# A change to a kernel

A Trainium2 kernel in Tile for eight cores. Each change is traced through the code before it is run; then its result is given, and at the end why.

## The inputs

From the reference program:

~~~python
D_MODEL = 2048
BATCH = 1
SEQ = 256
DEPTH = 1
CHUNK = 64
H_A = 8
DK_A = 128
DV_A = 128
D_A = H_A * DK_A
H_B = 8
DH_B = 128
D_B = H_B * DH_B
N_PAST_CHUNKS = 8
BAND = N_PAST_CHUNKS + 1
REL_FUTURE = CHUNK - 1
REL_PAST = 2 * CHUNK - 1
N_REL = REL_FUTURE + REL_PAST + 1
D_FF = -(-8 * D_MODEL // (3 * 256)) * 256
N_IN = 4 * D_A + 3 * D_B + 2 * D_MODEL
EPS = 1e-6
kernel_name = "hybrid_hgrn2_chunkattn_gated_block"
_drawn_inputs = setup_float32
def setup_float32(seed: int = 0) -> dict:
    key = jax.random.key(0)
    ks = jax.random.split(key, 16)
    f32 = jnp.float32
    def nrm(k, shape, scale):
        return jax.random.normal(k, shape, f32) * scale
    return {
        "x": nrm(ks[0], (BATCH, SEQ, D_MODEL), 1.0),
        "w_in": nrm(ks[1], (DEPTH, D_MODEL, N_IN), D_MODEL ** -0.5),
        "b_gate": nrm(ks[2], (DEPTH, 2 * D_MODEL), 0.02),
        "norm_mix": 1.0 + nrm(ks[3], (DEPTH, D_MODEL), 0.02),
        "norm_ffn": 1.0 + nrm(ks[4], (DEPTH, D_MODEL), 0.02),
        "hgrn_lb_logits": nrm(ks[5], (DEPTH + 1, D_A), 0.5),
        "hgrn_out_gain": 1.0 + nrm(ks[6], (DEPTH, D_A), 0.02),
        "q_gain": 1.0 + nrm(ks[7], (DEPTH, DH_B), 0.02),
        "k_gain": 1.0 + nrm(ks[8], (DEPTH, DH_B), 0.02),
        "rel_bias": nrm(ks[9], (DEPTH, H_B, N_REL), 0.1),
        "w_proj_a": nrm(ks[10], (DEPTH, D_A, D_MODEL), D_A ** -0.5),
        "w_proj_b": nrm(ks[11], (DEPTH, D_B, D_MODEL), D_B ** -0.5),
        "w_out": nrm(ks[12], (DEPTH, D_MODEL, D_MODEL), D_MODEL ** -0.5),
        "w_ffn_in": nrm(ks[13], (DEPTH, D_MODEL, 2 * D_FF), D_MODEL ** -0.5),
        "w_ffn_out": nrm(ks[14], (DEPTH, D_FF, D_MODEL), D_FF ** -0.5),
    }
def setup_float32(seed=0):
    import zlib
    import numpy as np
    out = dict(_drawn_inputs(seed))
    spreads = {}
    factors = {'b_gate': 8.0,
     'norm_mix': 5.508,
     'norm_ffn': 16.623,
     'hgrn_lb_logits': 2.881,
     'hgrn_out_gain': 7.943,
     'q_gain': 8.0,
     'k_gain': 8.0,
     'rel_bias': 24.472}
    for name, (base, spread) in spreads.items():
        noise = np.random.default_rng([zlib.crc32(name.encode()), seed]).standard_normal(out[name].shape)
        drawn = base * np.exp(spread * noise) if base else spread * noise
        out[name] = __import__('jax').numpy.asarray(drawn.astype(out[name].dtype))
    for name, factor in factors.items():
        out[name] = (out[name] * factor).astype(out[name].dtype)
    return out
def setup_inputs():
    return {k: jnp.asarray(v).astype(jnp.bfloat16) for k, v in setup_float32(0).items()}
~~~

## The kernel

This version passes the check below.

~~~python
import numpy as np
import ml_dtypes
from concourse import bass, mybir
ACT = mybir.ActivationFunctionType
OP = mybir.AluOpType
BF = mybir.dt.bfloat16
F32 = mybir.dt.float32
I32 = mybir.dt.int32
AX = mybir.AxisListType
GROUPS = [list(range(8))]
EIGHT = ("core_a", "core_b", "hbm")
EPS = 1e-6
D = 2048
KT = 16
FH = 704
SYNC = mybir.DependencyInfo(mybir.DependencyClass.Sync, mybir.DependencyReason.DATA)
LEVELS = (128, 64, 32, 16, 8, 4, 2, 1)
C_ID, C_J, C_MASK, C_BLK = 0, 128, 256, 448
def input_shard_spec():
    return {
        "norm_ffn": (None, EIGHT),
        "hgrn_lb_logits": (None, EIGHT),
        "hgrn_out_gain": (None, EIGHT),
        "rel_bias": (None, EIGHT, None),
        "w_proj_a": (None, None, EIGHT),
        "w_proj_b": (None, None, EIGHT),
        "w_out": (None, None, EIGHT),
        "w_ffn_out": (None, None, EIGHT),
    }
def _constants():
    c = np.zeros((128, 576), np.float32)
    c[:, C_ID : C_ID + 128] = np.eye(128)
    c[:, C_J : C_J + 128] = np.eye(128)[::-1]
    s = (np.arange(128) % 32)[:, None]
    t = np.arange(32)[None, :]
    for j, b in enumerate((16, 8, 4, 2, 1)):
        ok = (s // (2 * b) == t // (2 * b)) & (s % (2 * b) < b) & (t % (2 * b) >= b)
        c[:, C_MASK + 32 * j : C_MASK + 32 * j + 32] = ok
    c[:, C_MASK + 160 : C_MASK + 192] = s == t
    c[:, C_BLK : C_BLK + 128] = (np.arange(128)[:, None] // 32) == (np.arange(128)[None, :] // 32)
    return c.astype(ml_dtypes.bfloat16)
def kernel(tc, ins, outs):
    nc = tc.nc
    V, S, P, T, Q = nc.vector, nc.scalar, nc.gpsimd, nc.tensor, nc.sync
    out = outs[0]
    consts = nc.inline_tensor(_constants(), name="consts_tab")
    relx = nc.dram_tensor("relx", [384], BF)
    with (
        tc.sbuf_pool(name="sb", bufs=1) as sb,
        tc.psum_pool(name="psA", bufs=4) as psA,
        tc.psum_pool(name="psB", bufs=4) as psB,
        tc.manual_schedule(engines={mybir.EngineType.PE, mybir.EngineType.SP, mybir.EngineType.DVE, mybir.EngineType.Activation, mybir.EngineType.Pool}),
    ):
        def bank(pool=psA):
            return pool.tile([128, 512], F32, name="bank", tag="bank")
        def bankb():
            return bank(psB)
        def tl(shape, dt, name, tag=None):
            return sb.tile(shape, dt, name=name, tag=tag or name)
        cst = tl([128, 576], BF, "cst")
        zid = tl([128, 384], BF, "zid")
        ones = tl([128, 1], BF, "ones")
        ident = cst[:, C_ID : C_ID + 128]
        anti = cst[:, C_J : C_J + 128]
        mask = cst[:, C_MASK : C_MASK + 192]
        blk = cst[:, C_BLK : C_BLK + 128]
        w_fq = tl([128, 2, KT, 128], BF, "w_fq", "s_fq")
        w_qk = tl([128, KT, 256], BF, "w_qk", "s_b")
        w_v = tl([128, KT, 128], BF, "w_v")
        w_ig = tl([128, KT, 256], BF, "w_ig", "s_ig")
        w_g = tl([128, KT, 512], BF, "w_g", "s_g")
        w_pa = tl([128, 8, 256], BF, "w_pa")
        w_pb = tl([128, 8, 256], BF, "w_pb")
        w_o = tl([128, KT, 256], BF, "w_o")
        w_fhi = tl([128, KT, 2, 320], BF, "w_fhi")
        w_half = tl([128, KT, 2, 64], BF, "w_half", "s_half")
        w_flo = tl([128, KT, 2, 384], BF, "w_flo")
        x_own = tl([128, 2, 256], BF, "x_own")
        x_sb = tl([128, 2, D], BF, "x_sb", "s_x")
        hT = tl([128, KT, 256], BF, "hT", "s_h")
        rmix = tl([16, 128], BF, "rmix")
        rows = tl([16, 128], BF, "rows")
        gmix = tl([128, 16], F32, "gmix")
        cols = tl([128, 16], F32, "cols")
        onesf = tl([128, 256], F32, "onesf")
        mhalf = tl([128, 4], F32, "mhalf")
        V.memset(rows[:], 0.0)
        V.memset(mhalf[:], -0.5)
        V.memset(onesf[:], 1.0)
        V.memset(ones[:], 1.0)
        V.memset(zid[:], 0.0)
        def rpow(dst, src):
            P.tensor_tensor(dst, src, mhalf[:, 0 : src.shape[-1]], OP.pow)
        snd = [[tl([128, 8, 128], BF, f"snd{i}{h}") for h in range(2)] for i in range(2)]
        for t in snd:
            for h in range(2):
                V.memset(t[h][:], 0.0)
        order = []
        depth = [4]
        def load(dst, src, after=None):
            n = depth[0]
            i = Q.dma_start(out=dst, in_=src).ins
            for dep in ([order[-n].name] if len(order) >= n else []) + ([after.name] if after else []):
                tc.add_manual_dep(i, dep, SYNC, reason="load order")
            order.append(i)
            return i
        Q.dma_start(out=rmix[:], in_=ins["norm_mix"][0, :].rearrange("(k p) -> k p", p=128))
        Q.dma_start(out=cst[:, 0:128], in_=consts[:, 0:128])
        xv = ins["x"][0].rearrange("(h p) d -> p h d", p=128)
        for c in range(2):
            load(x_sb[:, :, 512 * c : 512 * c + 512], xv[:, :, 512 * c : 512 * c + 512])
        tc.keep_in_program_order(S.preload_act_table_set("exp_and_others"))
        P.dma_start(out=rows[6:8], in_=ins["hgrn_lb_logits"][:, :])
        P.dma_start(out=rows[8:9], in_=ins["q_gain"][:, :])
        P.dma_start(out=rows[9:10], in_=ins["k_gain"][:, :])
        P.dma_start(out=rows[0:2], in_=ins["norm_ffn"][0, :].rearrange("(k p) -> k p", p=128))
        pid_q = nc.sync.partition_id()
        pid_p = nc.gpsimd.partition_id()
        pid_s = nc.scalar.partition_id()
        pid_v = nc.vector.partition_id()
        rel_row = tl([1, 384], BF, "rel_row")
        gain_bc = tl([128, 128], BF, "gain_bc")
        for j in range(2):
            P.dma_start(
                out=rows[2 + 2 * j : 4 + 2 * j],
                in_=ins["b_gate"][0, bass.ds(pid_p * 256 + D * j, 256)].rearrange("(k p) -> k p", p=128),
            )
        P.dma_start(out=rel_row[:, 64:255], in_=ins["rel_bias"][0, :, :])
        P.dma_start(out=cst[:, 128:576], in_=consts[:, 128:576])
        P.dma_start(out=gain_bc[:], in_=ins["hgrn_out_gain"][0, :].partition_broadcast(128))
        wi = ins["w_in"][0].rearrange("(k p) n -> p k n", p=128)
        def load_x(c):
            load(x_sb[:, :, 512 * c : 512 * c + 512], xv[:, :, 512 * c : 512 * c + 512])
        def load_qk(ks):
            for k in ks:
                load(w_qk[:, k : k + 4], wi[:, k : k + 4, bass.ds(pid_q * 256 + 4096, 256)])
        def load_heads(dst, ty):
            for k in range(0, KT, 4):
                load(dst[:, k : k + 4], wi[:, k : k + 4, bass.ds(pid_q * 128 + 1024 * ty, 128)])
        def load_ig(ks, after=None):
            for k in ks:
                load(w_ig[:, k : k + 4], wi[:, k : k + 4, bass.ds(pid_q * 256 + 2048, 256)], after)
                after = None
        def load_gates(j, ks, after=None):
            for k in ks:
                load(
                    w_g[:, k : k + 4, 256 * j : 256 * j + 256],
                    wi[:, k : k + 4, bass.ds(pid_q * 256 + 7168 + D * j, 256)],
                    after,
                )
                after = None
        K4 = range(0, KT, 4)
        load_qk(K4[:1])
        load_x(2)
        load_x(3)
        load_qk(K4[1:])
        load_heads(w_fq[:, 0], 1)
        load_ig(K4[:2])
        def load_proj():
            for w, nm in ((w_pb, "w_proj_b"), (w_pa, "w_proj_a")):
                for k in range(0, 8, 4):
                    load(w[:, k : k + 4], ins[nm][0].rearrange("(k p) n -> p k n", p=128)[:, k : k + 4])
        def load_out(after):
            for k in range(0, KT, 4):
                load(w_o[:, k : k + 4], ins["w_out"][0].rearrange("(k p) n -> p k n", p=128)[:, k : k + 4], after if k == 0 else None)
        wf = ins["w_ffn_in"][0].rearrange("(r e p) n -> p e r n", e=2, p=128)
        def load_ffn(hi, ks, after):
            t, c0, w = (w_fhi, 384, 320) if hi else (w_flo, 0, 384)
            n = ks.step
            for k in ks:
                for u in range(2):
                    load(t[:, k : k + n, u], wf[:, k // 8, k % 8 : k % 8 + n, bass.ds(pid_q * FH + 5632 * u + c0, w)], after)
                    after = None
        def warm(n):
            p = bank()
            for _ in range(n):
                T.matmul(p[:, 0:384], zid[:, 0:128], zid[:], start=True, stop=True)
        warm(6)
        pc = bankb()
        T.matmul(pc[:, 0:16], rmix[:], ident[0:16, 0:16], start=True, stop=True)
        V.tensor_copy(gmix[:], pc[:, 0:16])
        warm(2)
        ss8 = tl([128, 2, 5], F32, "ss8")
        V.memset(ss8[:, :, 4:5], EPS)
        ss = tl([128, 2], F32, "ss")
        rstd = tl([128, 2], F32, "rstd")
        junk = tl([128, D], BF, "junk", "s_E")
        diag = tl([128, 256], F32, "diag")
        R = tl([128, 256], F32, "R")
        hbg = tl([128, 4], F32, "hbg")
        lb = tl([128, 8], F32, "lb")
        qk = tl([128, 1], F32, "qk")
        G = tl([128, 256], BF, "G")
        c1, c2, c4, nc4 = (lb[:, i : i + 1] for i in (2, 3, 4, 5))
        pqk = [bank() for _ in range(2)]
        def project_qk(ks):
            for k in ks:
                for h in range(2):
                    T.matmul(pqk[h][:, 0:256], hT[:, k, 128 * h : 128 * h + 128], w_qk[:, k], start=k == 0, stop=k == KT - 1)
        def transpose(c):
            for h in range(2):
                pt = bankb()
                for j in range(4):
                    k = 4 * c + j
                    T.matmul(pt[:, 128 * j : 128 * j + 128], x_sb[:, h, 128 * k : 128 * k + 128], ident, start=True, stop=True)
                hs = slice(128 * h, 128 * h + 128)
                V.tensor_tensor(
                    hT[:, 4 * c : 4 * c + 4, hs],
                    pt[:].rearrange("p (k t) -> p k t", k=4),
                    gmix[:, 4 * c : 4 * c + 4].unsqueeze(2).to_broadcast([128, 4, 128]),
                    OP.mult,
                )
            for h in range(2):
                S.activation(junk[:, 512 * c : 512 * c + 512], x_sb[:, h, 512 * c : 512 * c + 512], ACT.Square, scale=D**-0.5, accum_out=ss8[:, h, c : c + 1])
        transpose(0)
        transpose(1)
        project_qk(range(0, 4))
        transpose(2)
        transpose(3)
        project_qk(range(4, KT))
        V.reduce_sum(ss[:], ss8[:], axis=AX.X)
        V.tensor_copy(zid[:, 128:256], ident)
        trow = tl([1, 128], BF, "trow")
        srow = tl([1, 128], BF, "srow")
        V.memset(trow[:], 0.0)
        V.memset(trow[:, 0:64], 1.0)
        V.memset(srow[:], 0.0)
        V.memset(srow[:, 64:128], -1e30)
        V.tensor_copy(rel_row[:, 0:64], rel_row[:, 64:65].to_broadcast([1, 64]))
        V.tensor_copy(rel_row[:, 255:384], rel_row[:, 254:255].to_broadcast([1, 129]))
        rpow(rstd[:], ss[:])
        for h in range(2):
            V.tensor_scalar(diag[:, 128 * h : 128 * h + 128], ident, rstd[:, h : h + 1], None, OP.mult)
        P.dma_start(out=relx[:].rearrange("(o n) -> o n", o=1), in_=rel_row[:])
        def tables():
            T.matmul(pc[:, 16:32], rows[:], ident[0:16, 0:16], start=True, stop=True)
            V.tensor_copy(cols[:], pc[:, 16:32])
            V.tensor_tensor(lb[:, 0:1], cols[:, 7:8], cols[:, 6:7], OP.subtract)
            S.activation(lb[:, 0:1], lb[:, 0:1], ACT.Exp)
            V.tensor_tensor(qk[:], cols[:, 8:9], cols[:, 9:10], OP.mult)
            V.tensor_scalar(hbg[:], cols[:, 2:6], 0.5, None, OP.mult)
            V.tensor_scalar(lb[:, 0:1], lb[:, 0:1], 1.0, None, OP.add)
            V.tensor_scalar(qk[:], qk[:], 128.0**-0.5, None, OP.mult)
            V.reciprocal(lb[:, 1:2], lb[:, 0:1])
            V.tensor_scalar(lb[:, 2:3], lb[:, 1:2], 0.5, 0.5, OP.mult, OP.add)
            V.tensor_scalar(lb[:, 3:4], lb[:, 1:2], -0.5, 0.5, OP.mult, OP.add)
            V.tensor_scalar(lb[:, 4:5], lb[:, 1:2], -0.25, 0.25, OP.mult, OP.add)
            V.tensor_scalar(lb[:, 5:6], lb[:, 1:2], 0.25, -0.25, OP.mult, OP.add)
        def scale_rows():
            pR = bankb()
            for h in range(2):
                w = slice(128 * h, 128 * h + 128)
                T.matmul(pR[:, w], onesf[:, 0:128], diag[:, w], start=True, stop=True)
            S.copy(R[:], pR[:, 0:256])
        xf = tl([128, 256], F32, "xf")
        th = tl([128, 256], F32, "th")
        thq = tl([128, 256], F32, "thq")
        lf = tl([128, 256], F32, "lf")
        b = tl([128, 256], F32, "b")
        k_ = tl([128, 256], BF, "k_")
        q_ = tl([128, 256], BF, "q_")
        d = tl([128, 8, 256], F32, "d", "s_x")
        E_ = tl([128, 8, 256], BF, "E", "s_E")
        qke = tl([128, 16, 256], BF, "qke", "s_qk")
        qe, ke = qke[:, 0:8], qke[:, 8:16]
        natB = tl([128, 2, 256], BF, "natB")
        natI = tl([128, 2, 256], BF, "natI")
        natV = tl([128, 256], BF, "natV")
        xq = tl([128, 256], F32, "xq")
        def sides(ap, B):
            v = ap.rearrange("p (n w) -> p n w", w=2 * B)
            return v[:, :, 0:B], v[:, :, B : 2 * B]
        def level_diff(ls, p1, p2):
            for l in ls:
                B = LEVELS[l]
                bl, br = sides(b[:], B)
                dl, dr = sides(d[:, l], B)
                mid = bl[:, :, B - 1 : B].to_broadcast([128, 128 // B, B])
                (P if B in p1 else V).tensor_tensor(dl, mid, bl, OP.subtract)
                (P if B in p2 else V).tensor_tensor(dr, br, mid, OP.subtract)
        def level_mult(l0, l1):
            n = l1 - l0
            V.tensor_tensor(ke[:, l0:l1], E_[:, l0:l1], k_[:].unsqueeze(1).to_broadcast([128, n, 256]), OP.mult)
            V.tensor_tensor(qe[:, l0:l1], E_[:, l0:l1], q_[:].unsqueeze(1).to_broadcast([128, n, 256]), OP.mult)
        def project(w):
            p = [bank() for _ in range(2)]
            n = w.shape[-1]
            for k in range(KT):
                for h in range(2):
                    T.matmul(p[h][:, 0:n], hT[:, k, 128 * h : 128 * h + 128], w[:, k], start=k == 0, stop=k == KT - 1)
                if k % 4 == 3 and k < KT - 1:
                    yield
            result["nat"] = p
        def hgrn_front():
            V.tensor_tensor(xf[:], pf[:, 0:256], R[:], OP.mult)
            S.activation(th[:], xf[:], ACT.Tanh, scale=0.5)
            S.preload_act_table_set("natural_log_exp_and_others")
            S.activation(lf[:], th[:], ACT.Ln, bias=c1, scale=c2)
            S.preload_act_table_set("exp_and_others")
            V.tensor_scalar(k_[:], th[:], nc4, c4, OP.mult, OP.add)
        def hgrn_scan():
            V.tensor_tensor_scan(b[:], onesf[:], lf[:], 0.0, OP.mult, OP.add)
            level_diff(range(0, 3), (32,), (32,))
        def hgrn_q():
            V.tensor_tensor(xq[:], pq[:, 0:256], R[:], OP.mult)
            S.activation(thq[:], xq[:], ACT.Tanh, scale=0.5)
        def hgrn_exp(l0, l1):
            S.activation(E_[:, l0:l1], d[:, l0:l1], ACT.Exp)
        def hgrn_mid():
            for l, B in enumerate(LEVELS[:3]):
                el, er = sides(E_[:, l], B)
                V.tensor_tensor(sides(ke[:, l], B)[0], el, sides(k_[:], B)[0], OP.mult)
                V.tensor_tensor(sides(qe[:, l], B)[1], er, sides(q_[:], B)[1], OP.mult)
            level_mult(3, 6)
        anchors = {}
        kk = tl([128, 4, 129], F32, "kk")
        V.memset(kk[:, :, 128:129], EPS)
        result = {}
        def attention():
            s4 = tl([128, 4], F32, "s4")
            r4 = tl([128, 4], F32, "r4")
            nb = natB[:].rearrange("p z (h c) -> p (z h) c", h=2)
            V.scalar_tensor_tensor(kk[:, :, 0:128], nb, 1.0 / 128, nb, OP.mult, OP.mult)
            V.reduce_sum(s4[:], kk[:], axis=AX.X)
            rpow(r4[:], s4[:])
            yield
            qn = tl([128, 4, 128], BF, "qn")
            pt = bankb()
            for c in (2, 3, 0, 1):
                V.tensor_scalar(qn[:, c], natB[:, c // 2, 128 * (c % 2) : 128 * (c % 2) + 128], r4[:, c : c + 1], None, OP.mult)
            for c in (2, 3, 0, 1):
                T.matmul(pt[:, 128 * c : 128 * c + 128], qn[:, c], ident, start=True, stop=True)
            yield
            qT = tl([128, 256], BF, "qT")
            kT = tl([128, 256], BF, "kT")
            S.copy(kT[:], pt[:, 256:512])
            S.activation(qT[:], pt[:, 0:256], ACT.Copy, scale=qk[:])
            yield
            sc = bankb()
            for h, j in ((0, 0), (1, 0), (1, 1)):
                o = sc[:, 128 * (h + j) : 128 * (h + j) + 128]
                T.matmul(o, G[:, 0:128] if j == h else G[:, 128:256], anti, start=True, stop=False)
                if j == h:
                    T.matmul(o, trow[:], srow[:], start=False, stop=False)
                T.matmul(o, qT[:, 128 * h : 128 * h + 128], kT[:, 128 * j : 128 * j + 128], start=False, stop=True)
            yield
            mx = tl([128, 2], F32, "mx")
            sm = tl([128, 2], F32, "sm")
            pr = [tl([128, 128 + 128 * h], BF, f"pr{h}") for h in range(2)]
            ws = [slice(0, 128), slice(128, 384)]
            for h in range(2):
                V.reduce_max(mx[:, h : h + 1], sc[:, ws[h]], axis=AX.X)
            V.tensor_scalar(mx[:], mx[:], -1.0, None, OP.mult)
            for h in range(2):
                S.activation(pr[h][:], sc[:, ws[h]], ACT.Exp, bias=mx[:, h : h + 1], accum_out=sm[:, h : h + 1])
            yield
            V.reciprocal(sm[:], sm[:])
            for h in range(2):
                V.tensor_scalar(pr[h][:], pr[h][:], sm[:, h : h + 1], None, OP.mult)
            pp = bankb()
            for c in range(3):
                T.matmul(pp[:, 128 * c : 128 * c + 128], pr[0][:] if c == 0 else pr[1][:, 128 * c - 128 : 128 * c], ident, start=True, stop=True)
            pT = tl([128, 384], BF, "pT")
            S.copy(pT[:], pp[:, 0:384])
            yield
            po = bankb()
            T.matmul(po[:, 0:128], natV[:, 0:128], pT[:, 0:128], start=True, stop=True)
            T.matmul(po[:, 128:256], natV[:, 0:128], pT[:, 128:256], start=True, stop=False)
            T.matmul(po[:, 128:256], natV[:, 128:256], pT[:, 256:384], start=False, stop=True)
            ys = tl([128, 256], BF, "ysB")
            S.activation(ys[:], po[:, 0:256], ACT.Copy, scale=0.5)
            gather(yB[:], ys[:])
        sc_a = bankb()
        V.memset(sc_a[:, 0:256], 0.0)
        def hgrn_scores():
            sc = sc_a
            sd = bankb()
            T.matmul(sc[:, 256:384], ke[:, 0, 0:128], qe[:, 0, 128:256], start=True, stop=True)
            for h in range(2):
                t0 = 128 * h
                T.matmul(sc[0:64, t0 + 64 : t0 + 128], ke[:, 1, t0 : t0 + 64], qe[:, 1, t0 + 64 : t0 + 128], start=True, stop=True)
                for m in range(2):
                    s0 = t0 + 64 * m
                    T.matmul(sc[64 * m : 64 * m + 32, s0 + 32 : s0 + 64], ke[:, 2, s0 : s0 + 32], qe[:, 2, s0 + 32 : s0 + 64], start=True, stop=True)
            for h in range(2):
                for m in range(4):
                    w = slice(128 * h + 32 * m, 128 * h + 32 * m + 32)
                    for j in range(6):
                        kk = ke[:, 3 + j, w] if j < 5 else k_[:, w]
                        qq = qe[:, 3 + j, w] if j < 5 else q_[:, w]
                        c = 192 * h + 32 * j
                        T.matmul(sd[32 * m : 32 * m + 32, c : c + 32], kk, qq, start=True, stop=True)
            xT = tl([128, 128], BF, "xT")
            S.copy(xT[:], sc[:, 256:384])
            yield
            mk = tl([128, 2, 6, 32], F32, "mk")
            V.tensor_tensor(
                mk[:],
                sd[:, 0:384].rearrange("p (h j t) -> p h j t", h=2, j=6),
                mask.rearrange("p (j t) -> p j t", j=6).unsqueeze(1).to_broadcast([128, 2, 6, 32]),
                OP.mult,
            )
            red = tl([128, 2, 32], F32, "red")
            V.reduce_sum(red[:], mk[:].rearrange("p h j t -> p h t j"), axis=AX.X)
            yield
            ex = tl([128, 2, 4, 32], F32, "ex")
            for h in range(2):
                V.tensor_tensor(ex[:, h], red[:, h].unsqueeze(1).to_broadcast([128, 4, 32]), blk.rearrange("p (m t) -> p m t", m=4), OP.mult)
            sT = tl([128, 2, 128], BF, "sT")
            V.tensor_tensor(sT[:], ex[:].rearrange("p h m t -> p h (m t)"), sc[:, 0:256].rearrange("p (h t) -> p h t", h=2), OP.add)
            result["xT"], result["sT"] = xT, sT
        def hgrn_out():
            xT, sT = result["xT"], result["sT"]
            po = po_a
            T.matmul(po[:, 0:128], sT[:, 0], natI[:, 0, 0:128], start=True, stop=True)
            T.matmul(po[:, 256:384], xT[:], natI[:, 0, 0:128], start=True, stop=False)
            T.matmul(po[:, 256:384], sT[:, 1], natI[:, 0, 128:256], start=False, stop=True)
            so = tl([128, 4], F32, "so")
            jk = tl([128, 129], BF, "jk2")
            ya = tl([128, 2, 128], BF, "ya")
            for h in range(2):
                S.activation(jk[:], po[:, 256 * h : 256 * h + 129], ACT.Square, scale=128**-0.5, accum_out=so[:, h : h + 1])
            rpow(so[:, 2:4], so[:, 0:2])
            yield
            gg = result["gg"]
            py = bankb()
            for h in range(2):
                V.scalar_tensor_tensor(ya[:, h], po[:, 256 * h : 256 * h + 128], so[:, 2 + h : 3 + h], gg[:, h], OP.mult, OP.mult)
                T.matmul(py[:, 128 * h : 128 * h + 128], ya[:, h], ident, start=True, stop=True)
            for h in range(2):
                ys = tl([128, 128], BF, f"ysA{h}")
                S.activation(ys[:], py[:, 128 * h : 128 * h + 128], ACT.Copy, scale=0.25)
                gather(yA[:, :, 128 * h : 128 * h + 128], ys[:])
        def gate_a():
            gg = tl([128, 2, 128], F32, "gg")
            gv = natI[:, 1].rearrange("p (h c) -> p h c", h=2)
            S.activation(gg[:], gv, ACT.Tanh, scale=0.5)
            V.scalar_tensor_tensor(gg[:], gg[:], 1.0, gv, OP.add, OP.mult)
            V.tensor_tensor(gg[:], gg[:], gain_bc[:].unsqueeze(1).to_broadcast([128, 2, 128]), OP.mult)
            result["gg"] = gg
        eg = tl([128, 4, 256], F32, "eg")
        pgs = {}
        def gate_mm(c, part):
            if part == 0:
                pgs[c] = bank()
            for k in range(8 * part, 8 * part + 8):
                T.matmul(pgs[c][:, 0:256], w_g[:, k, 128 * c : 128 * c + 128], hT[:, k], start=k == 0, stop=k == KT - 1)
        def gate_ev(c):
            xg = tl([128, 256], F32, f"xg{c}", ("xf", "th")[c % 2])
            V.tensor_tensor(xg[:], pgs[c][:, 0:256], R[:], OP.mult)
            S.activation(eg[:, c], xg[:], ACT.Tanh, bias=hbg[:, c : c + 1], scale=0.5)
        def run(gen, n):
            for _ in range(n):
                next(gen, None)
        rcv = [tl([128, 2, 8, 128], BF, "rcv_qk", "s_half"), tl([128, 2, 8, 128], BF, "rcv_ig", "s_y")]
        pig = project(w_ig)
        att, scores = attention(), hgrn_scores()
        with tc.collective(replica_groups=GROUPS, shared_outs=[t[:, h] for t in rcv for h in range(2)], sems=4) as cc0:
            sems0 = list(cc0.sems)
            def swap(i, p):
                pv = [t[:, 0:256].rearrange("p (a c) -> p a c", a=2) for t in p]
                S.activation(snd[i][0][:, bass.ds((pid_s % 4) * 2, 2)], pv[0], ACT.Copy, scale=rstd[:, 0:1])
                anchors[f"s{i}"] = V.tensor_scalar(snd[i][1][:, bass.ds((pid_v % 4) * 2, 2)], pv[1], rstd[:, 1:2], None, OP.mult).ins
                for h in range(2):
                    sem = sems0.pop(0)
                    inc = cc0.remote_dma_broadcast_einops(rcv[i][:, h], snd[i][h][:], remote_sem=sem, rearrange="R p S f -> S p R f")
                    cc0.wait_inc(sem, inc, acquire=[rcv[i][:, h]])
            def unpack(i, dst):
                for z in range(2):
                    V.tensor_copy(
                        dst[:, z].rearrange("p (h o f) -> p h o f", h=2, o=1),
                        rcv[i][:].rearrange("p h (z s) f -> p h z s f", z=2)[:, :, z, bass.ds(pid_v // 2, 1)],
                    )
            swap(0, pqk)
            P.tensor_copy(x_own[:], x_sb[:, :, bass.ds(pid_p * 256, 256)])
            P.dma_start(out=G[:], in_=bass.AP(relx, 0, [[1, 128], [1, 256]]))
            load_ig(K4[2:], anchors["s0"])
            load_heads(w_fq[:, 1], 0)
            load_heads(w_v, 6)
            load_gates(0, K4)
            tables()
            pf = bank()
            for k in range(KT):
                T.matmul(pf[:, 0:256], w_fq[:, 0, k], hT[:, k], start=k == 0, stop=k == KT - 1)
                if k == 7:
                    scale_rows()
            hgrn_front()
            unpack(0, natB)
            run(att, 1)
            hgrn_scan()
            run(pig, 3)
            run(att, 1)
            run(pig, 1)
            run(att, 1)
            swap(1, result["nat"])
            load_gates(1, K4)
            load_proj()
            load_out(None)
            hgrn_exp(0, 3)
            level_diff(range(3, 8), (16, 4), (8, 2))
            pq = bank()
            for k in range(KT):
                T.matmul(pq[:, 0:256], w_fq[:, 1, k], hT[:, k], start=k == 0, stop=k == KT - 1)
                if k == 7:
                    run(att, 1)
            run(att, 1)
            hgrn_exp(3, 6)
            hgrn_q()
            hgrn_exp(6, 8)
            pv = [bank() for _ in range(2)]
            for k in range(KT):
                for h in range(2):
                    T.matmul(pv[h][:, 0:128], hT[:, k, 128 * h : 128 * h + 128], w_v[:, k], start=k == 0, stop=k == KT - 1)
                if k == 7:
                    run(att, 1)
            for h in range(2):
                S.activation(natV[:, 128 * h : 128 * h + 128], pv[h][:, 0:128], ACT.Copy, scale=rstd[:, h : h + 1])
            V.scalar_tensor_tensor(q_[:], thq[:], 1.0, xq[:], OP.add, OP.mult)
            hgrn_mid()
            level_mult(6, 8)
            gate_mm(0, 0)
            run(scores, 1)
            unpack(1, natI)
            run(scores, 1)
            gate_mm(0, 1)
            gate_mm(1, 0)
            run(scores, 1)
            gate_mm(1, 1)
        po_a = bankb()
        for h in range(2):
            V.memset(po_a[:, 256 * h + 128 : 256 * h + 129], (EPS * 128) ** 0.5)
        yA = tl([128, 8, 256], BF, "yA", "s_y")
        yB = tl([128, 8, 256], BF, "yB", "s_yB")
        mAll = [tl([128, 2, 8, 128], BF, f"mAll{h}", ("s_E", "s_x")[h]) for h in range(2)]
        gAll = tl([128, 2, 8, 256], BF, "gAll", "s_qk")
        sAll = tl([8, 256], F32, "sAll")
        x1b = [tl([128, 2, 128], BF, f"x1b{h}") for h in range(2)]
        def proj(h, c):
            w = slice(128 * h, 128 * h + 128)
            pm = bank()
            for i, wt, y in ((1, w_pb, yB), (0, w_pa, yA)):
                o = pm[:, 128 * i : 128 * i + 128]
                for k in range(8):
                    T.matmul(o, wt[:, k, 128 * c : 128 * c + 128], y[:, k, w], start=k == 0, stop=k == 7)
            m2 = tl([128, 2, 128], F32, f"m2{c}")
            V.scalar_tensor_tensor(m2[:], eg[:, c::2, w], 1.0, pm[:, 0:256].rearrange("p (i t) -> p i t", i=2), OP.add, OP.mult)
            ms = tl([128, 128], BF, f"ms{h}{c}")
            anchors[f"m{h}{c}"] = V.tensor_tensor(ms[:], m2[:, 0], m2[:, 1], OP.add).ins
            return ms
        w2lo = tl([128, 8, 3, 256], BF, "w2lo", "s_b")
        w2hi = tl([128, 8, 2, 256], BF, "w2hi", "s_fq")
        w2h = tl([128, 4, 256], BF, "w2h", "s_ig")
        shared = [yB[:], sAll[:], yA[:, :, 0:128], yA[:, :, 128:256]]
        shared += [m[:, c] for m in mAll for c in range(2)]
        shared += [gAll[:, c, :, 128 * h : 128 * h + 128] for h in range(2) for c in range(2)]
        with tc.collective(replica_groups=GROUPS, shared_outs=shared, sems=12) as cc:
            sems = list(cc.sems)
            def gather(dst, src, pat="R p f -> S p R f"):
                sem = sems.pop(0)
                inc = cc.remote_dma_broadcast_einops(dst, src, remote_sem=sem, repeat=pat)
                cc.wait_inc(sem, inc, acquire=[dst])
            PAT3 = "R p c f -> S p R c f"
            out_a = hgrn_out()
            run(att, 1)
            run(out_a, 1)
            gate_a()
            gate_mm(2, 0)
            gate_ev(0)
            gate_ev(1)
            gate_mm(2, 1)
            run(out_a, 1)
            gate_ev(2)
            gate_mm(3, 0)
            gate_mm(3, 1)
            gate_ev(3)
            load_ffn(True, K4[:1], None)
            for h in range(2):
                for c in range(2):
                    gather(mAll[h][:, c], proj(h, c)[:])
            load_ffn(True, K4[1:2], anchors["m01"])
            def wout(h):
                gx = tl([128, 2, 128], BF, f"gx{h}")
                px = []
                for e in range(2):
                    px.append(bank())
                    o = px[e][:, 0:128]
                    T.matmul(o, x_own[:, h, 128 * e : 128 * e + 128], ident, start=True, stop=False)
                    for c in range(2):
                        for r in range(8):
                            T.matmul(o, w_o[:, 2 * r + c, 128 * e : 128 * e + 128], mAll[h][:, c, r], start=False, stop=c * r == 7)
                    anchors[f"g{h}"] = V.tensor_scalar(gx[:, e], o, cols[:, e : e + 1], None, OP.mult).ins
                    gather(gAll[:, e, :, 128 * h : 128 * h + 128], gx[:, e])
                return px
            def norm_out(h, px):
                sq = tl([128, 2, 128], BF, f"sq{h}")
                for e in range(2):
                    S.activation(sq[:, e], px[e][:, 0:128], ACT.Square)
                    V.tensor_copy(x1b[h][:, e], px[e][:, 0:128])
                for e in range(2):
                    T.matmul(pq[0:1, 128 * h : 128 * h + 128], ones[:, 0:1], sq[:, e], start=e == 0, stop=e == 1)
            pxs = [wout(h) for h in range(2)]
            pq = bankb()
            for h in range(2):
                norm_out(h, pxs[h])
            sr = tl([1, 256], F32, "sr")
            S.copy(sr[:], pq[0:1, 0:256])
            gather(sAll[:], sr[:], "R p f -> S (R p) f")
            load_ffn(True, K4[2:], anchors["g1"])
            load_ffn(False, K4, None)
            w2d = ins["w_ffn_out"][0].rearrange("(r f) n -> r f n", r=8)
            for f in range(2):
                for q in range(0, 8, 4):
                    load(w2hi[:, q : q + 4, f], w2d[q : q + 4, 384 + 128 * f : 512 + 128 * f].rearrange("r p n -> p r n"))
            for q in range(2):
                load(w2h[64 * q : 64 * q + 64], w2d.rearrange("(a z) f n -> z f a n", z=2)[q, 640:704])
            for f in range(3):
                for q in range(0, 8, 4):
                    load(w2lo[:, q : q + 4, f], w2d[q : q + 4, 128 * f : 128 + 128 * f].rearrange("r p n -> p r n"))
        aHi = tl([128, 8, 2, 256], BF, "aHi", "s_h")
        aLo = tl([128, 8, 3, 256], BF, "aLo", "s_g")
        aH = tl([128, 8, 256], BF, "aH", "s_y")
        fAll = [tl([128, 8, 256], BF, f"fAll{i}", t) for i, t in enumerate(("s_x", "s_yB"))]
        shared2 = [aH[0:64], aHi[:], aLo[:, :, 0:2], aLo[:, :, 2], fAll[0][:], fAll[1][:, :, 0:128], fAll[1][:, :, 128:256]]
        with tc.collective(replica_groups=GROUPS, shared_outs=shared2, sems=7) as cc:
            sems = list(cc.sems)
            rb = tl([128, 256], F32, "rb")
            s2 = tl([128, 4], F32, "s2")
            diag2 = tl([128, 256], F32, "diag2", "diag")
            def scale_a():
                pq = bankb()
                for h in range(2):
                    T.matmul(pq[:, h : h + 1], sAll[:, 128 * h : 128 * h + 128], onesf[0:8, 0:1], start=True, stop=True)
                V.tensor_scalar(s2[:, 0:2], pq[:, 0:2], 1.0 / D, EPS, OP.mult, OP.add)
                rpow(s2[:, 2:4], s2[:, 0:2])
                for h in range(2):
                    V.tensor_scalar(diag2[:, 128 * h : 128 * h + 128], ident, s2[:, 2 + h : 3 + h], None, OP.mult)
            def scale_b():
                pb = bankb()
                T.matmul(pb[:, 0:256], onesf[:, 0:128], diag2[:], start=True, stop=True)
                S.copy(rb[:], pb[:, 0:256])
            def ffn_hi():
                pg = [[bank(), bank()], [bank(), bank()], [bankb(), None]]
                for k in range(0, KT, 2):
                    S.copy(w_half[:, k : k + 2], w_fhi[:, k : k + 2, :, 256:320])
                for k in range(KT):
                    if k == 6:
                        scale_a()
                    if k == 13:
                        scale_b()
                    for j in range(3):
                        for u in range(2):
                            if j < 2:
                                w = w_fhi[:, k, u, 128 * j : 128 * j + 128]
                            elif u == 0:
                                w = w_half[:, k].rearrange("p u c -> p (u c)")
                            else:
                                continue
                            T.matmul(pg[j][u][:, 0:256], w, gAll[:, k // 8, k % 8], start=k == 0, stop=k == KT - 1)
                return pg
            def ffn_lo(j):
                pgu = [bankb(), bankb()] if j % 2 == 0 else [bank(), bank()]
                for u in range(2):
                    for k in range(KT):
                        T.matmul(pgu[u][:, 0:256], w_flo[:, k, u, 128 * j : 128 * j + 128], gAll[:, k // 8, k % 8], start=k == 0, stop=k == KT - 1)
                return pgu
            def glu(dst, gv, uv, n):
                z = tl([128, 256], F32, "z")
                V.tensor_tensor(z[0:n], gv, rb[0:n], OP.mult)
                ez = tl([128, 256], F32, "ez")
                S.activation(ez[0:n], z[0:n], ACT.Tanh, scale=0.5)
                zu = tl([128, 256], F32, "zu")
                V.scalar_tensor_tensor(zu[0:n], uv, 0.5, rb[0:n], OP.mult, OP.mult)
                V.tensor_tensor(zu[0:n], zu[0:n], z[0:n], OP.mult)
                V.scalar_tensor_tensor(dst, ez[0:n], 1.0, zu[0:n], OP.add, OP.mult)
            pg = ffn_hi()
            tH = pg[2][0]
            u5 = tl([64, 256], F32, "u5")
            S.copy(u5[:], tH[64:128, 0:256])
            actH = tl([64, 256], BF, "actH")
            glu(actH[:], tH[0:64, 0:256], u5[:], 64)
            gather(aH[0:64], actH[:])
            actHi = tl([128, 2, 256], BF, "actHi")
            actLo = tl([128, 3, 256], BF, "actLo")
            lo = [ffn_lo(0)]
            for j in range(2):
                glu(actHi[:, j], pg[j][0][:, 0:256], pg[j][1][:, 0:256], 128)
            gather(aHi[:], actHi[:], PAT3)
            for j in range(3):
                if j < 2:
                    lo.append(ffn_lo(j + 1))
                glu(actLo[:, j], lo[j][0][:, 0:256], lo[j][1][:, 0:256], 128)
                if j == 0:
                    V.tensor_copy(aH[64:128, 0:8:2], aH[0:64, 1:8:2])
                if j == 1:
                    gather(aLo[:, :, 0:2], actLo[:, 0:2], PAT3)
            gather(aLo[:, :, 2], actLo[:, 2])
            done = 0
            for h, c0, n in ((0, 0, 256), (1, 0, 128), (1, 128, 128)):
                po = bank()
                cs = slice(c0, c0 + n)
                ts = slice(128 * h, 128 * h + 128)
                for a in range(4):
                    T.matmul(po[:, 0:n], aH[:, 2 * a, ts], w2h[:, a, cs], start=a == 0, stop=False)
                for i in range(2):
                    for r in range(8):
                        T.matmul(po[:, 0:n], aHi[:, r, i, ts], w2hi[:, r, i, cs], start=False, stop=False)
                for j in range(3):
                    for r in range(8):
                        T.matmul(po[:, 0:n], aLo[:, r, j, ts], w2lo[:, r, j, cs], start=False, stop=False)
                for e in range(2):
                    z0 = 128 - 128 * e + c0
                    T.matmul(po[:, 0:n], x1b[h][:, e], zid[:, z0 : z0 + n], start=False, stop=e == 1)
                f = tl([128, n], BF, f"f{done}")
                S.copy(f[:], po[:, 0:n])
                gather(fAll[h][:, :, cs], f[:])
                if c0 + n == 256:
                    Q.dma_start(out=out[0, ts, :], in_=fAll[h][:].rearrange("p r c -> p (r c)"))
                done += 1
~~~

## The check

Each version is built for the chip and then run in the instruction-level simulator with its race detector on. The run must end, and the outputs must be finite and agree with the reference within bounds. A version can fail by a data race, a semaphore race, a deadlock, NaN or inf, wrong values, a read of memory that it has not written, or a refusal by the build. The simulator fills memory that was never written with NaN and refuses most reads of bytes that still belong to an earlier tile. Tile gives a tile its slot at its first write; tiles of one tag take their slots in the order in which the code first writes them, while other ready work may be reordered; a deadlock over slots is found when the kernel is built.

## Change 1, to the kernel above

~~~diff
--- before.py
+++ after.py
@@ -92,9 +92,8 @@
         def rpow(dst, src):
             P.tensor_tensor(dst, src, mhalf[:, 0 : src.shape[-1]], OP.pow)
         snd = [[tl([128, 8, 128], BF, f"snd{i}{h}") for h in range(2)] for i in range(2)]
-        for t in snd:
-            for h in range(2):
-                V.memset(t[h][:], 0.0)
+        for h in range(2):
+            V.memset(snd[0][h][:], 0.0)
         order = []
         depth = [4]
         def load(dst, src, after=None):
@@ -104,10 +103,10 @@
                 tc.add_manual_dep(i, dep, SYNC, reason="load order")
             order.append(i)
             return i
-        Q.dma_start(out=rmix[:], in_=ins["norm_mix"][0, :].rearrange("(k p) -> k p", p=128))
-        Q.dma_start(out=cst[:, 0:128], in_=consts[:, 0:128])
+        P.dma_start(out=rmix[:], in_=ins["norm_mix"][0, :].rearrange("(k p) -> k p", p=128))
+        P.dma_start(out=cst[:, 0:128], in_=consts[:, 0:128])
         xv = ins["x"][0].rearrange("(h p) d -> p h d", p=128)
-        for c in range(2):
+        for c in range(4):
             load(x_sb[:, :, 512 * c : 512 * c + 512], xv[:, :, 512 * c : 512 * c + 512])
         tc.keep_in_program_order(S.preload_act_table_set("exp_and_others"))
         P.dma_start(out=rows[6:8], in_=ins["hgrn_lb_logits"][:, :])
@@ -129,8 +128,6 @@
         P.dma_start(out=cst[:, 128:576], in_=consts[:, 128:576])
         P.dma_start(out=gain_bc[:], in_=ins["hgrn_out_gain"][0, :].partition_broadcast(128))
         wi = ins["w_in"][0].rearrange("(k p) n -> p k n", p=128)
-        def load_x(c):
-            load(x_sb[:, :, 512 * c : 512 * c + 512], xv[:, :, 512 * c : 512 * c + 512])
         def load_qk(ks):
             for k in ks:
                 load(w_qk[:, k : k + 4], wi[:, k : k + 4, bass.ds(pid_q * 256 + 4096, 256)])
@@ -150,12 +147,11 @@
                 )
                 after = None
         K4 = range(0, KT, 4)
-        load_qk(K4[:1])
-        load_x(2)
-        load_x(3)
-        load_qk(K4[1:])
         load_heads(w_fq[:, 0], 1)
-        load_ig(K4[:2])
+        load_qk(K4)
+        load_heads(w_fq[:, 1], 0)
+        for h in range(2):
+            P.memset(snd[1][h][:], 0.0)
         def load_proj():
             for w, nm in ((w_pb, "w_proj_b"), (w_pa, "w_proj_a")):
                 for k in range(0, 8, 4):
@@ -212,12 +208,19 @@
                 )
             for h in range(2):
                 S.activation(junk[:, 512 * c : 512 * c + 512], x_sb[:, h, 512 * c : 512 * c + 512], ACT.Square, scale=D**-0.5, accum_out=ss8[:, h, c : c + 1])
+        def project_f(ks):
+            for k in ks:
+                T.matmul(pf[:, 0:256], w_fq[:, 0, k], hT[:, k], start=k == 0, stop=k == KT - 1)
+        pf = bank()
         transpose(0)
+        warm(2)
         transpose(1)
-        project_qk(range(0, 4))
+        warm(2)
+        project_f(range(0, 4))
         transpose(2)
+        project_f(range(4, 8))
         transpose(3)
-        project_qk(range(4, KT))
+        project_f(range(8, KT))
         V.reduce_sum(ss[:], ss8[:], axis=AX.X)
         V.tensor_copy(zid[:, 128:256], ident)
         trow = tl([1, 128], BF, "trow")
@@ -278,10 +281,9 @@
                 mid = bl[:, :, B - 1 : B].to_broadcast([128, 128 // B, B])
                 (P if B in p1 else V).tensor_tensor(dl, mid, bl, OP.subtract)
                 (P if B in p2 else V).tensor_tensor(dr, br, mid, OP.subtract)
-        def level_mult(l0, l1):
+        def level_mult(dst, src, l0, l1):
             n = l1 - l0
-            V.tensor_tensor(ke[:, l0:l1], E_[:, l0:l1], k_[:].unsqueeze(1).to_broadcast([128, n, 256]), OP.mult)
-            V.tensor_tensor(qe[:, l0:l1], E_[:, l0:l1], q_[:].unsqueeze(1).to_broadcast([128, n, 256]), OP.mult)
+            V.tensor_tensor(dst[:, l0:l1], E_[:, l0:l1], src[:].unsqueeze(1).to_broadcast([128, n, 256]), OP.mult)
         def project(w):
             p = [bank() for _ in range(2)]
             n = w.shape[-1]
@@ -300,18 +302,14 @@
             V.tensor_scalar(k_[:], th[:], nc4, c4, OP.mult, OP.add)
         def hgrn_scan():
             V.tensor_tensor_scan(b[:], onesf[:], lf[:], 0.0, OP.mult, OP.add)
-            level_diff(range(0, 3), (32,), (32,))
         def hgrn_q():
             V.tensor_tensor(xq[:], pq[:, 0:256], R[:], OP.mult)
             S.activation(thq[:], xq[:], ACT.Tanh, scale=0.5)
         def hgrn_exp(l0, l1):
             S.activation(E_[:, l0:l1], d[:, l0:l1], ACT.Exp)
-        def hgrn_mid():
+        def side_mult(dst, src, s):
             for l, B in enumerate(LEVELS[:3]):
-                el, er = sides(E_[:, l], B)
-                V.tensor_tensor(sides(ke[:, l], B)[0], el, sides(k_[:], B)[0], OP.mult)
-                V.tensor_tensor(sides(qe[:, l], B)[1], er, sides(q_[:], B)[1], OP.mult)
-            level_mult(3, 6)
+                V.tensor_tensor(sides(dst[:, l], B)[s], sides(E_[:, l], B)[s], sides(src[:], B)[s], OP.mult)
         anchors = {}
         kk = tl([128, 4, 129], F32, "kk")
         V.memset(kk[:, :, 128:129], EPS)
@@ -321,6 +319,7 @@
             r4 = tl([128, 4], F32, "r4")
             nb = natB[:].rearrange("p z (h c) -> p (z h) c", h=2)
             V.scalar_tensor_tensor(kk[:, :, 0:128], nb, 1.0 / 128, nb, OP.mult, OP.mult)
+            yield
             V.reduce_sum(s4[:], kk[:], axis=AX.X)
             rpow(r4[:], s4[:])
             yield
@@ -367,9 +366,10 @@
             T.matmul(po[:, 0:128], natV[:, 0:128], pT[:, 0:128], start=True, stop=True)
             T.matmul(po[:, 128:256], natV[:, 0:128], pT[:, 128:256], start=True, stop=False)
             T.matmul(po[:, 128:256], natV[:, 128:256], pT[:, 256:384], start=False, stop=True)
-            ys = tl([128, 256], BF, "ysB")
-            S.activation(ys[:], po[:, 0:256], ACT.Copy, scale=0.5)
-            gather(yB[:], ys[:])
+            for h in range(2):
+                ys = tl([128, 128], BF, f"ysB{h}")
+                S.activation(ys[:], po[:, 128 * h : 128 * h + 128], ACT.Copy, scale=0.5)
+                gather(yB[:, :, 128 * h : 128 * h + 128], ys[:])
         sc_a = bankb()
         V.memset(sc_a[:, 0:256], 0.0)
         def hgrn_scores():
@@ -429,7 +429,7 @@
                 T.matmul(py[:, 128 * h : 128 * h + 128], ya[:, h], ident, start=True, stop=True)
             for h in range(2):
                 ys = tl([128, 128], BF, f"ysA{h}")
-                S.activation(ys[:], py[:, 128 * h : 128 * h + 128], ACT.Copy, scale=0.25)
+                anchors["ya"] = S.activation(ys[:], py[:, 128 * h : 128 * h + 128], ACT.Copy, scale=0.25).ins
                 gather(yA[:, :, 128 * h : 128 * h + 128], ys[:])
         def gate_a():
             gg = tl([128, 2, 128], F32, "gg")
@@ -471,61 +471,51 @@
                         dst[:, z].rearrange("p (h o f) -> p h o f", h=2, o=1),
                         rcv[i][:].rearrange("p h (z s) f -> p h z s f", z=2)[:, :, z, bass.ds(pid_v // 2, 1)],
                     )
+            tables()
+            project_qk(range(0, 4))
+            scale_rows()
+            project_qk(range(4, KT))
+            hgrn_front()
+            hgrn_scan()
             swap(0, pqk)
-            P.tensor_copy(x_own[:], x_sb[:, :, bass.ds(pid_p * 256, 256)])
+            load_ig(K4, anchors["s0"])
+            load_gates(0, K4)
+            load_heads(w_v, 6)
+            level_diff(range(0, 3), (32,), (32,))
+            level_diff(range(3, 8), (16, 4), (8, 2))
             P.dma_start(out=G[:], in_=bass.AP(relx, 0, [[1, 128], [1, 256]]))
-            load_ig(K4[2:], anchors["s0"])
-            load_heads(w_fq[:, 1], 0)
-            load_heads(w_v, 6)
-            load_gates(0, K4)
-            tables()
-            pf = bank()
+            hgrn_exp(0, 3)
+            pq = bank()
             for k in range(KT):
-                T.matmul(pf[:, 0:256], w_fq[:, 0, k], hT[:, k], start=k == 0, stop=k == KT - 1)
-                if k == 7:
-                    scale_rows()
-            hgrn_front()
+                T.matmul(pq[:, 0:256], w_fq[:, 1, k], hT[:, k], start=k == 0, stop=k == KT - 1)
+            hgrn_exp(3, 6)
+            hgrn_q()
+            hgrn_exp(6, 8)
+            side_mult(ke, k_, 0)
             unpack(0, natB)
             run(att, 1)
-            hgrn_scan()
-            run(pig, 3)
-            run(att, 1)
-            run(pig, 1)
-            run(att, 1)
+            V.scalar_tensor_tensor(q_[:], thq[:], 1.0, xq[:], OP.add, OP.mult)
+            level_mult(ke, k_, 3, 6)
+            side_mult(qe, q_, 1)
+            level_mult(qe, q_, 3, 6)
+            level_mult(ke, k_, 6, 8)
+            level_mult(qe, q_, 6, 8)
+            P.tensor_copy(x_own[:], x_sb[:, :, bass.ds(pid_p * 256, 256)])
+            run(pig, 4)
             swap(1, result["nat"])
             load_gates(1, K4)
             load_proj()
-            load_out(None)
-            hgrn_exp(0, 3)
-            level_diff(range(3, 8), (16, 4), (8, 2))
-            pq = bank()
-            for k in range(KT):
-                T.matmul(pq[:, 0:256], w_fq[:, 1, k], hT[:, k], start=k == 0, stop=k == KT - 1)
-                if k == 7:
-                    run(att, 1)
             run(att, 1)
-            hgrn_exp(3, 6)
-            hgrn_q()
-            hgrn_exp(6, 8)
-            pv = [bank() for _ in range(2)]
-            for k in range(KT):
-                for h in range(2):
-                    T.matmul(pv[h][:, 0:128], hT[:, k, 128 * h : 128 * h + 128], w_v[:, k], start=k == 0, stop=k == KT - 1)
-                if k == 7:
-                    run(att, 1)
-            for h in range(2):
-                S.activation(natV[:, 128 * h : 128 * h + 128], pv[h][:, 0:128], ACT.Copy, scale=rstd[:, h : h + 1])
-            V.scalar_tensor_tensor(q_[:], thq[:], 1.0, xq[:], OP.add, OP.mult)
-            hgrn_mid()
-            level_mult(6, 8)
+            run(scores, 1)
+            run(att, 1)
             gate_mm(0, 0)
+            run(att, 1)
+            run(scores, 1)
+            run(att, 1)
+            gate_mm(0, 1)
             run(scores, 1)
             unpack(1, natI)
-            run(scores, 1)
-            gate_mm(0, 1)
-            gate_mm(1, 0)
-            run(scores, 1)
-            gate_mm(1, 1)
+            run(att, 1)
         po_a = bankb()
         for h in range(2):
             V.memset(po_a[:, 256 * h + 128 : 256 * h + 129], (EPS * 128) ** 0.5)
@@ -538,7 +528,7 @@
         def proj(h, c):
             w = slice(128 * h, 128 * h + 128)
             pm = bank()
-            for i, wt, y in ((1, w_pb, yB), (0, w_pa, yA)):
+            for i, wt, y in ((0, w_pa, yA), (1, w_pb, yB)):
                 o = pm[:, 128 * i : 128 * i + 128]
                 for k in range(8):
                     T.matmul(o, wt[:, k, 128 * c : 128 * c + 128], y[:, k, w], start=k == 0, stop=k == 7)
@@ -550,10 +540,10 @@
         w2lo = tl([128, 8, 3, 256], BF, "w2lo", "s_b")
         w2hi = tl([128, 8, 2, 256], BF, "w2hi", "s_fq")
         w2h = tl([128, 4, 256], BF, "w2h", "s_ig")
-        shared = [yB[:], sAll[:], yA[:, :, 0:128], yA[:, :, 128:256]]
+        shared = [sAll[:]] + [y[:, :, 128 * h : 128 * h + 128] for y in (yA, yB) for h in range(2)]
         shared += [m[:, c] for m in mAll for c in range(2)]
         shared += [gAll[:, c, :, 128 * h : 128 * h + 128] for h in range(2) for c in range(2)]
-        with tc.collective(replica_groups=GROUPS, shared_outs=shared, sems=12) as cc:
+        with tc.collective(replica_groups=GROUPS, shared_outs=shared, sems=13) as cc:
             sems = list(cc.sems)
             def gather(dst, src, pat="R p f -> S p R f"):
                 sem = sems.pop(0)
@@ -561,14 +551,25 @@
                 cc.wait_inc(sem, inc, acquire=[dst])
             PAT3 = "R p c f -> S p R c f"
             out_a = hgrn_out()
-            run(att, 1)
             run(out_a, 1)
             gate_a()
+            gate_mm(1, 0)
+            run(att, 1)
+            gate_mm(1, 1)
+            pv = [bank() for _ in range(2)]
+            for k in range(KT):
+                for h in range(2):
+                    T.matmul(pv[h][:, 0:128], hT[:, k, 128 * h : 128 * h + 128], w_v[:, k], start=k == 0, stop=k == KT - 1)
+                if k == 7:
+                    run(out_a, 1)
+            for h in range(2):
+                S.activation(natV[:, 128 * h : 128 * h + 128], pv[h][:, 0:128], ACT.Copy, scale=rstd[:, h : h + 1])
+            load_out(anchors["ya"])
             gate_mm(2, 0)
+            run(att, 1)
             gate_ev(0)
             gate_ev(1)
             gate_mm(2, 1)
-            run(out_a, 1)
             gate_ev(2)
             gate_mm(3, 0)
             gate_mm(3, 1)
~~~

### Trace

1. The diff, hunk by hunk.
 - `snd[1]` memsets leave Vector for GpSimd, issued after the early loads.
 - `rmix` and `cst[:, 0:128]` load from the GpSimd queue; the four `x_sb` loads run together.
 - Weight loads are reordered: `w_fq[:, 0]`, `w_qk`, `w_fq[:, 1]`; `load_x` is gone.
 - `project_f` fills `pf` during the transposes, with two more `warm(2)` banks from psA.
 - `level_mult` takes a destination and a source; `hgrn_mid` becomes `side_mult`; `level_diff(range(0, 3), ...)` leaves `hgrn_scan`.
 - `attention` gains one `yield`; `yB` is gathered in two halves from `ysB0`, `ysB1`; `anchors["ya"]` is new.
 - The `cc0` body is reordered, with `P.tensor_copy(x_own[:], ...)` moved to after the level work.
 - `proj` takes `yA` first; `shared` has 13 entries and `sems=13`; the `pv`/`natV` work and `load_out` move into `cc`.

2. `snd[1]`: is it zeroed before it is used? `P.memset(snd[1][h][:], 0.0)` is traced well before `swap(1, ...)`, which writes two of its eight column blocks and broadcasts the tile. Same tiles and names, so the cross-engine order is a tracked write-after-write. GpSimd may write SBUF. Closed.

3. `rmix` and `cst[:, 0:128]` are both read by `T.matmul(pc[:, 0:16], rmix[:], ident[0:16, 0:16], ...)`; those reads follow the writes in the trace whichever queue issues them. The remaining constants are still written by the DMA of `cst[:, 128:576]`. Nothing lost.

4. psA slots, four of them, by first write: warm, warm, warm, warm, `pf`, `pqk[0]`, `pqk[1]`, `pq`, two `pig`, `pgs[0]`, `pgs[1]`, two `pv`, `pgs[2]`. Warm banks have no reader and free on their last matmul.
 - First trips: `pf`, `pqk[0]`, `pqk[1]` are live together, three banks. `hgrn_front` reads `pf` and `swap(0, pqk)` reads the pair, before `pq` and `pig` are written in the text.
 - Middle: `pq` is read by `hgrn_q`; the `pig` pair is read by `swap(1, ...)`, before `gate_mm(0, 0)`.
 - Last: `pgs[0]`, `pgs[1]`, `pv[0]`, `pv[1]` are four live banks. `pgs[2]` then needs `S.activation(natV..., pv[h]...)`, which precedes `gate_mm(2, 0)` and needs only earlier matmuls. Inside the `pv` loop, `run(out_a, 1)` needs `gg`, written by `gate_a()` earlier. No cycle here.

5. psB: `pc` is held until `tables()`, `sc_a` from its memset to the third scores stage. With `pR` or a `pt`, the peak is three. Then `sc_a`, `sd`, `pt` are three; `sd` goes at the second scores stage, `pt` at the fourth attention stage. Four slots suffice.

6. `attention` now has eight pieces. Runs: one after `unpack(0, natB)`, then after `load_proj()`, after the first scores run, after `gate_mm(0, 0)`, after the second scores run, and after `unpack(1, natI)`: six in `cc0`. In `cc`, the seventh follows `gate_mm(1, 0)`, the eighth follows `gate_mm(2, 0)`. The eighth reads `natV`, written just above, and calls `gather`, defined by then. The count holds.

7. Semaphores in `cc`: `yA` 2, `yB` 2, `mAll` 4, `gAll` 4, `sAll` 1, total 13, equal to `sems=13` and to the number of entries in `shared`. Each acquired slice has its own entry. It balances.

8. Level operands: `ke` left sides and levels 3 to 7 come from `side_mult(ke, k_, 0)`, `level_mult(ke, k_, 3, 6)` and `(6, 8)`; `qe` likewise after `q_`. `hgrn_scores` reads only left `ke` and right `qe` for levels 0 to 2. All bytes are written before the first scores run.

9. The moved `x_own` copy. Which other tiles use the slot of its source? `x_sb = tl([128, 2, D], BF, "x_sb", "s_x")` and `d = tl([128, 8, 256], F32, "d", "s_x")`. Per partition: 2 × 2048 × 2 = 8192 bytes and 8 × 256 × 4 = 8192 bytes. The pool is `bufs=1`, so there is one slot. `d` can have it only when every access of `x_sb` is over.

10. Accesses of `x_sb`: the loads, the transposing matmuls, the `ACT.Square` activations, and `P.tensor_copy(x_own[:], x_sb[:, :, bass.ds(pid_p * 256, 256)])`. Before the change, that copy stood directly after `swap(0, pqk)`, and the first write of `d` came later, in `hgrn_scan`. Now the order after `swap(0, pqk)` is `level_diff(range(0, 3), (32,), (32,))`, `level_diff(range(3, 8), (16, 4), (8, 2))`, the exps, `pq`, `unpack`, the multiplies, and only then the copy.

11. Run `level_diff` by hand. l = 0, B = 128: neither set holds 128, so Vector writes `d[:, 0]`, the first write of `d`; it needs the `s_x` slot. l = 1, B = 64: Vector. l = 2, B = 32: `(P if B in p1 else V)` and its twin for `p2` select GpSimd, which writes both sides of `d[:, 2]`. In the second call, B = 16 and 4 put left sides on GpSimd, B = 8 and 2 right sides; B = 1 is on Vector.

12. Could the copy still go ahead of those GpSimd instructions? `tc.manual_schedule(engines={...})` names `mybir.EngineType.Pool` with the other four engines, so each engine's stream is as written. GpSimd meets its `d[:, 2]` subtractions first and the copy later. The Trainium skill's page on PSUM calls the GpSimd queue strict FIFO, so a blocked subtraction is not overtaken at run time.

13. The cycle follows. The slot for `d` needs the release of `x_sb`; that release needs the `x_own` copy; the copy stands behind GpSimd's writes of `d`; those need the slot for `d`. Vector also stops at its write of `d[:, 0]`, and `hgrn_exp(0, 3)` on Scalar stops behind it. The chain involves no data value and no timing. Could the copy instead read overwritten bytes? That would require `d` to take the slot while an access of `x_sb` is outstanding, which the slot rule does not grant.

14. Two of the other shared tags: `s_E` passes from `junk` to `E_` with all `junk` writes in `transpose`, traced earlier. `s_y` passes from `rcv[1]` to `yA` after `unpack(1, natI)`, which precedes `cc`. `load_out(anchors["ya"])` takes its anchor after `run(out_a, 1)` in the `pv` loop has set it. None of these adds a cycle.

15. Weighing. Banks, semaphores, generator counts and level operands hold. The one fault is the `s_x` slot: the last read of `x_sb` now stands behind GpSimd's writes of `d` on the same in-order engine. It is met on every schedule that keeps GpSimd's written order, and before any value is computed, because a slot deadlock is found at build. The remaining doubt is whether the copy, ready early, could be lifted ahead despite the manual schedule. The forecast is a deadlock.

Verdict before the run: it deadlocks (chance of passing: 5 in 100).

### Result

The version deadlocked.

~~~text
concourse.bass_interp.DeadlockException: Deadlock detected!
Tile d_305 (needed by I-396, InstTensorTensor from kernel.py::282) is waiting for a slot of tag 's_x' of pool 'sb' (bufs=1); all of that tag's slots are held by x_sb_120.
If the tiles on a line above must be live at the same time, raise bufs= for their tag or give some of them another tag.
Core 0, ins I-397, InstTensorTensor from kernel.py::283 deadlocked waiting for instruction I-396, InstTensorTensor from kernel.py::282 to start in instruction I-397
Core 0, ins I-398, InstTensorTensor from kernel.py::282 deadlocked waiting for instruction I-397, InstTensorTensor from kernel.py::283 to start in instruction I-398
Core 0, ins I-399, InstTensorTensor from kernel.py::283 deadlocked waiting for instruction I-398, InstTensorTensor from kernel.py::282 to start in instruction I-399
Core 0, ins I-402, InstTensorTensor from kernel.py::282 deadlocked waiting for instruction I-401, InstTensorTensor from kernel.py::283 to start in instruction I-402
Core 0, ins I-403, InstTensorTensor from kernel.py::283 deadlocked waiting for instruction I-399, InstTensorTensor from kernel.py::283 to start in instruction I-403
Core 0, ins I-407, InstTensorTensor from kernel.py::283 deadlocke
~~~

## Trying a fix

Step 13 found it: I-396, at line 282, is the Vector write of `d[:, 0]`, waiting for the only `s_x` slot, held by `x_sb_120`. I-402 stands behind I-401: GpSimd's `d` writes, ahead of the `x_own` copy. The copy must precede both `level_diff` calls.

~~~diff
--- before.py
+++ after.py
@@ -479,4 +479,5 @@
             hgrn_scan()
             swap(0, pqk)
+            P.tensor_copy(x_own[:], x_sb[:, :, bass.ds(pid_p * 256, 256)])
             load_ig(K4, anchors["s0"])
             load_gates(0, K4)
@@ -501,5 +502,4 @@
             level_mult(ke, k_, 6, 8)
             level_mult(qe, q_, 6, 8)
-            P.tensor_copy(x_own[:], x_sb[:, :, bass.ds(pid_p * 256, 256)])
             run(pig, 4)
             swap(1, result["nat"])
~~~

GpSimd then reads `x_sb` before its first write of `d`, so the `s_x` slot is released without waiting for that write. The copy needs only the loads, and no tile or byte is added. Peak bank use stays at four in psA, the 13 semaphores match the 13 gathers, and all eight attention pieces run. The remaining risk is a fault in the reordered collectives that the build deadlock hid; a pass is likely. Chance of passing: 88 in 100.

The patched version passed the check.

The run confirms that moving the copy ends the slot deadlock and that it hid no second fault that the check finds. It cures the fault and gives up only the copy's late place, so GpSimd's `d` subtractions now follow it. "The copy must precede both `level_diff` calls" is too strong: by the code, putting GpSimd's share of `level_diff` on Vector would also break the cycle, untested.

## Why change 1 failed

The deciding rule comes from the code and the slot rule together: with `bufs=1`, a tile gets the slot of its tag only once every access of the earlier tile is over. An engine whose order `tc.manual_schedule` fixes must not have to pass a write of the new tile, or an instruction that waits for one, to reach an access of the old tile. The kernel before the change was protected by its order: the copy right after `swap(0, pqk)`, with `level_diff` later.

On a chip. The build stops while the instructions are being ordered, so no program exists and nothing reaches a chip.

The trace in hindsight. The forecast before the first run was right, and steps 9 to 13 decided it. Recounted: 13 gathers against `sems=13`, and eight attention pieces with six runs in `cc0` and two in `cc`, all hold.

Step 5 is false in "With `pR` or a `pt`, the peak is three": the transposes write two `pt` banks each while `pc` is live, and nothing on TensorE between `transpose(0)` and `transpose(1)` waits for Vector to read them, so three `pt` banks can be live beside `pc`. Four slots suffice in the patched version.

Step 9 names too few tiles: `mAll[1]` and `fAll[0]` also carry tag `s_x`. Both are first written after the `cc0` block, so they take no part in the cycle.

The result settles the doubt in step 15 about the copy being lifted ahead: it was not. The patched version passes with the banks, generators, semaphores and operands of steps 4 to 8 unchanged, so no failure of the check was hidden there.

To carry over. When a change reorders an access of a tile whose tag has one slot, or the first write of the tile that next takes that slot, check that no access of the old tile must wait, through its engine's fixed order or through its dependences, for a write of the new one.
